# A change to a kernel

A Trainium2 kernel in Tile. Each change is traced through the code before it is run; then its result is given, and at the end why.

## The inputs

From the reference program:

~~~python
D_MODEL = 1024
BATCH = 1
SEQ = 512
DEPTH = 1
MEM_LEN = 256
EPS = 1e-6
MLA_HEADS = 8
Q_LORA = 384
KV_LORA = 256
D_NOPE = 64
D_ROPE = 32
D_QK = D_NOPE + D_ROPE
D_V = 64
MLA_WIDTH = MLA_HEADS * D_V
ROPE_THETA = 10000.0
Q_BLOCK = 128
SSM_GROUPS = 32
SSM_GROUP_CH = 16
SSM_WIDTH = SSM_GROUPS * SSM_GROUP_CH
SSM_STATE = 64
DT_MIN = 1e-3
DT_MAX = 1e-1
X_HEADS = 4
X_HEAD_DIM = 128
X_WIDTH = X_HEADS * X_HEAD_DIM
N_BRANCH = 3
D_FF = 2816
CONV_WIDTH = 3
IN_WIDTH = Q_LORA + KV_LORA + D_ROPE + SSM_WIDTH + X_WIDTH + N_BRANCH * D_MODEL
kernel_name = "hybrid_mla_s5_memxattn_convffn"
~~~

The reference program's inputs, by name, type and shape:

~~~text
x: float32 [1, 512, 1024]
mem: float32 [1, 256, 1024]
positions: int32 [1, 512]
norm_mix_g: float32 [1, 1024]
w_in: float32 [1, 1024, 4768]
q_a_norm_g: float32 [1, 384]
w_q_b: float32 [1, 384, 768]
kv_a_norm_g: float32 [1, 256]
w_kv_b: float32 [1, 256, 1024]
q_norm_g: float32 [1, 96]
k_norm_g: float32 [1, 96]
w_o_mla: float32 [1, 512, 1024]
ssm_lambda_re: float32 [1, 32, 64]
ssm_lambda_im: float32 [1, 32, 64]
ssm_log_dt: float32 [1, 32]
ssm_b_re: float32 [1, 32, 64, 16]
ssm_b_im: float32 [1, 32, 64, 16]
ssm_c_re: float32 [1, 32, 16, 64]
ssm_c_im: float32 [1, 32, 16, 64]
ssm_d: float32 [1, 32, 16]
w_glu: float32 [1, 512, 512]
b_glu: float32 [1, 512]
w_o_ssm: float32 [1, 512, 1024]
mem_norm_g: float32 [1, 1024]
w_mem_kv: float32 [1, 1024, 1024]
xq_norm_g: float32 [1, 128]
xk_norm_g: float32 [1, 128]
w_o_cross: float32 [1, 512, 1024]
b_gate: float32 [1, 3072]
w_out: float32 [1, 1024, 1024]
norm_ffn_g: float32 [1, 1024]
w_up: float32 [1, 1024, 5632]
conv_w: float32 [1, 3, 5632]
conv_b: float32 [1, 5632]
w_down: float32 [1, 2816, 1024]
~~~

## The kernel

This version passes the check below. Parts that the changes do not touch are left out, as marked.

~~~python
from contextlib import ExitStack
import numpy as np
import concourse.bass as bass
import concourse.tile as tile
from concourse import mybir
from concourse._compat import with_exitstack
from concourse.masks import make_identity
F32 = mybir.dt.float32
F32R = mybir.dt.float32r
I32 = mybir.dt.int32
AF = mybir.ActivationFunctionType
ALU = mybir.AluOpType
AX = mybir.AxisListType
D, L, MEM = 1024, 512, 256
KC = D // 128
NT = L // 128
QL, KVL, NOPE, ROPE, DQK, DV, HEADS = 384, 256, 64, 32, 96, 64, 8
SW, XW, XH, XD = 512, 512, 4, 128
DFF = 2816
NFF = DFF // 128
GP = 16
EPS = 1e-6
NK2 = 63
THETA = 10000.0
PV = {}
_o = 0
for _n, _w in (("norm_mix_g", 8), ("q_a_g", 3), ("kv_a_g", 2), ("mem_g", 8), ("b_gate", 24), ("b_glu", 4),
               ("norm_ffn_g", 8), ("conv_w", 132), ("conv_b", 44), ("xq_g", 1), ("xk_g", 1),
               ("q_g", 1), ("k_nope_g", 1), ("inv_freq", 1), ("sign", 1)):
    PV[_n] = _o
    _o += _w
NPV = _o
def _split_bits(v, bits):
    m, e = np.frexp(v)
    return float(np.ldexp(np.floor(m * 2.0 ** bits) / 2.0 ** bits, e))
TWO_PI = 2.0 * np.pi
P1 = _split_bits(TWO_PI, 12)
P2 = _split_bits(TWO_PI - P1, 12)
P3 = float(np.float32(TWO_PI - P1 - P2))
MAGIC = 12582912.0
PI_LO = 3.1415925
@with_exitstack
def hybrid_layer_kernel(ctx, tc, xT, memT, pos, pv, grow, lam, sbc, dcol, wu, wa, wkr, wqb, wkvb, wglu, wxq, wmem,
                        wg, woa, wob, woc, wout, wup, wdn, outT, dbg=None):
    nc = tc.nc
    V, S, P, T = nc.vector, nc.scalar, nc.gpsimd, nc.tensor
    cp = ctx.enter_context(tc.tile_pool(name="const", bufs=1))
    k8p = ctx.enter_context(tc.tile_pool(name="k8", bufs=4))
    k2p = ctx.enter_context(tc.tile_pool(name="k2", bufs=NK2))
    smp = ctx.enter_context(tc.tile_pool(name="sml", bufs=24))
    wrp = ctx.enter_context(tc.tile_pool(name="wr", bufs=3))
    wsp = ctx.enter_context(tc.tile_pool(name="ws", bufs=3))
    psp = ctx.enter_context(tc.tile_pool(name="ps", bufs=1, space=bass.MemoryType.PSUM))
    cnt = [0]
    def nm(b):
        cnt[0] += 1
        return f"{b}_{cnt[0]}"
    def k8(shape, dt=F32, b="k8"):
        return k8p.tile(shape, dt, tag="k8", name=nm(b))
    def k2(shape, dt=F32, b="k2"):
        return k2p.tile(shape, dt, tag="k2", name=nm(b))
    def sml(shape, b="sm"):
        return smp.tile(shape, F32, tag="sml", name=nm(b))
    def sml32(shape, b):
        return smp.tile(shape, F32, tag="s32", name=nm(b), bufs=2)
    def cst(shape, dt=F32, b="c"):
        n = nm(b)
        return cp.tile(shape, dt, tag=n, name=n)
    PSB = {"mm": 3, "sc": 2, "tr": 2, "sm": 1}
    def ps(tag, shape=None):
        return psp.tile(shape or [128, 512], F32, tag=tag, name=nm("ps" + tag), bufs=PSB[tag])
    def tt(out, a, b, op, eng=None):
        (eng or V).tensor_tensor(out, a, b, op=op)
    def mul(out, a, b, eng=None):
        tt(out, a, b, ALU.mult, eng)
    def add(out, a, b, eng=None):
        tt(out, a, b, ALU.add, eng)
    def sub(out, a, b, eng=None):
        tt(out, a, b, ALU.subtract, eng)
    def ts(out, a, s1, s2, o0, o1, eng=None):
        (eng or V).tensor_scalar(out, a, s1, s2, op0=o0, op1=o1)
    def split(hi, lo, src, scale=None):
        if scale is None:
            S.activation(hi, src, AF.Copy)
            sub(lo, src, hi.bitcast(F32))
        else:
            S.activation(hi, src, AF.Copy, scale=scale)
            V.scalar_tensor_tensor(lo, src, scale, hi.bitcast(F32), op0=ALU.mult, op1=ALU.subtract)
    def rsqrt(out, in_, n):
        P.tensor_tensor(out, in_, mhalf[:, :n], op=ALU.pow)
    def bc(ap, shape):
        return ap.to_broadcast(shape)
    def wunit(src, cols):
        r = wrp.tile([128, 1024], F32, tag="wr", name=nm("wr"))
        nc.sync.dma_start(r[:, :cols], src)
        s = wsp.tile([128, 2, 1024], F32R, tag="ws", name=nm("ws"))
        split(s[:, 0, :cols], s[:, 1, :cols], r[:, :cols])
        return s
    def mm3(out, lh, ll, rh, rl, start, stop):
        T.matmul(out, lh, rh, start=start, stop=False)
        T.matmul(out, lh, rl, start=False, stop=False)
        T.matmul(out, ll, rh, start=False, stop=stop)
    pvt = cst([128, NPV], b="pv")
    nc.gpsimd.dma_start(pvt, pv)
    def pc(name, i=0):
        return pvt[:, PV[name] + i:PV[name] + i + 1]
    ones = cst([128, 1], b="ones")
    V.memset(ones, 1.0)
    mhalf = cst([128, 32], b="mhalf")
    V.memset(mhalf, -0.5)
    idt = cst([128, 128], b="idt")
    make_identity(nc, idt)
    idr = cst([128, 128], F32R, b="idr")
    V.tensor_copy(idr, idt)
    mtmp = k2([128, 128], b="mtmp")
    P.memset(mtmp, 0.0)
    P.affine_select(out=mtmp, in_=mtmp, compare_op=ALU.is_ge, fill=-1e30, base=0, pattern=[[-1, 128]],
                    channel_multiplier=1)
    maskr = cst([128, 128], F32R, b="maskr")
    V.tensor_copy(maskr, mtmp)
    xs = [[k2([128, L], F32R, b="xs") for _ in range(KC)] for _ in range(2)]
    acc = k2([128, L], b="accx")
    ups = [ps("mm"), ps("mm"), ps("mm"), ps("sc")]
    us = []
    for kc in range(KC):
        xc = k2([128, L], b="xc")
        nc.sync.dma_start(xc, xT[:, kc])
        if kc % 2 == 0:
            us.append(wunit(wu[:, kc:kc + 2].rearrange("p k n -> p (k n)"), 1024))
        split(xs[0][kc], xs[1][kc], xc, scale=pc("norm_mix_g", kc))
        if kc == 0:
            S.activation(acc, xc, AF.Square)
        else:
            sq = k2([128, L], b="sqx")
            S.activation(sq, xc, AF.Square)
            add(acc, acc, sq, P)
        u = us[kc // 2]
        w = slice((kc % 2) * 512, (kc % 2) * 512 + 512)
        for s in range(4):
            mm3(ups[s], xs[0][kc][:, s::4], xs[1][kc][:, s::4], u[:, 0, w], u[:, 1, w], kc == 0, kc == KC - 1)
    pm = ps("sm")
    for t in range(4):
        T.matmul(pm[:, t:t + 1], acc[:, t * 128:(t + 1) * 128], ones, start=True, stop=True)
        T.matmul(pm[:, 4 + t:5 + t], acc[:, t::4], ones, start=True, stop=True)
    mx = cst([128, 8], b="mx")
    ts(mx, pm[:, :8], 1.0 / D, EPS, ALU.mult, ALU.add)
    rx = cst([128, 8], b="rx")
    rsqrt(rx, mx, 8)
    ex = cst([128, 4], b="ex")
    ts(ex, mx[:, :4], EPS, None, ALU.mult, ALU.bypass)
    def bcast_rows(dst, r):
        pb = ps("mm")
        for t in range(4):
            T.matmul(pb[:, t * 128:(t + 1) * 128], bc(r[:, t:t + 1], [128, 128]), idt, start=True, stop=True)
        V.tensor_copy(dst, pb)
    rB = cp.tile([128, L], F32, tag="rB", name="rB")
    bcast_rows(rB, rx)
    UA = k8([128, GP, 4, 32], b="UA")
    for s in range(4):
        S.activation(UA[:, :, s], ups[s].rearrange("p (g c) -> p g c", c=32), AF.Copy, scale=rx[:, 4 + s:5 + s])
    def reduce_angle(a, k, kh):
        ts(k, a, 1.0 / TWO_PI, MAGIC, ALU.mult, ALU.add)
        ts(k, k, -MAGIC, None, ALU.add, ALU.bypass)
# ... lines 164 to 173 left out
        ts(a, a, PI_LO, -PI_LO, ALU.min, ALU.max)
    def cmul(dr, di, xr, xi, ar, ai, t1, t2, eng):
        mul(t1, xr, ar, eng)
        mul(t2, xi, ai, eng)
        sub(dr, t1, t2, eng)
        mul(t1, xr, ai, eng)
        mul(t2, xi, ar, eng)
        add(di, t1, t2, eng)
    ss = {}
    def ssm_params():
        lm = cst([128, 3, GP], b="lam")
        nc.gpsimd.dma_start(lm, lam)
        dc = cst([32, GP], b="dcol")
        nc.gpsimd.dma_start(dc, dcol)
        lr, li = lm[:, 0], lm[:, 1]
        w = [cst([128, GP], b="sw") for _ in range(15)]
        dt, mag, th, k, kh, sn, cs, ar, ai, er, den, fr, fi, t1, m4 = w
        S.activation(dt, lm[:, 2], AF.Exp)
        mul(mag, lr, dt)
        S.activation(mag, mag, AF.Exp)
        mul(th, li, dt)
        reduce_angle(th, k, kh)
        S.activation(sn, th, AF.Sin)
        S.activation(cs, th, AF.Sin, scale=0.5)
        mul(cs, cs, cs)
        ts(cs, cs, -2.0, 1.0, ALU.mult, ALU.add)
        mul(ar, mag, cs)
        mul(ai, mag, sn)
        ts(er, ar, -1.0, None, ALU.add, ALU.bypass)
        mul(den, lr, lr)
        mul(t1, li, li)
        add(den, den, t1)
        V.reciprocal(den, den)
        mul(fr, er, lr)
        mul(t1, ai, li)
        add(fr, fr, t1)
        mul(fr, fr, den)
        mul(fi, ai, lr)
        mul(t1, er, li)
        sub(fi, fi, t1)
        mul(fi, fi, den)
        mul(m4, mag, mag)
        mul(m4, m4, m4)
        pw = []
        c, sv = cs, sn
        for i in range(8):
            c2, s2 = cst([128, GP], b="pwc"), cst([128, GP], b="pws")
            mul(t1, sv, sv)
            mul(c2, c, c)
            sub(c2, c2, t1)
            mul(t1, c, sv)
            ts(s2, t1, 2.0, None, ALU.mult, ALU.bypass)
            c, sv = c2, s2
            if i >= 1:
                pw.append((c, sv))
        ss.update(ar=ar, ai=ai, fr=fr, fi=fi, m4=m4, dc=dc, pw=pw)
    def gen_ssm():
# ... lines 231 to 235 left out
        t1, t2, cn = bt[:, 4], bt[:, 5], bt[:, 6]
        def b16(x):
            return bc(x.unsqueeze(2), [128, GP, 16])
# ... lines 239 to 243 left out
        t1, t2 = ci, bt[:, 7]
# ... lines 245 to 255 left out
        U = []
        for g in range(4):
            pt = ps("tr", [128, 4, 128])
# ... lines 259 to 262 left out
        yield
        def pad(src, n):
            d = k2([128, 4 * n, 2, 16], b="pad")
            P.memset(d, 0.0)
            for h in range(2):
                S.copy(d[64 * h:64 * h + 64, :, h], src[64 * h:64 * h + 64])
            return d.rearrange("p (g n) h c -> p g n (h c)", n=n)
        yTs = k8([128, 4, L], b="yT")
        ss["y"] = yTs
        for g in range(4):
            gs = slice(4 * g, 4 * g + 4)
            def b3(x, n):
                return bc(x[:, gs].unsqueeze(2), [128, 4, n])
# ... lines 276 to 279 left out
            BT = [k2([128, 4, 128], b="BT") for _ in range(2)]
            for r in range(2):
                pt = ps("tr", [128, 4, 128])
# ... lines 283 to 287 left out
            pk = ps("tr", [128, 4, 128])
# ... lines 289 to 298 left out
            M = k2(sh, b="M")
# ... lines 300 to 303 left out
            E = [k2([128, 4, 128], b="E") for _ in range(2)]
# ... lines 305 to 314 left out
            z = [ps("sc", [128, 4, 128]) for _ in range(2)]
# ... lines 316 to 327 left out
            Y = [a, b]
# ... lines 329 to 333 left out
            X = [k2(zs, b="X") for _ in range(2)]
# ... lines 335 to 345 left out
            py = ps("sc", [128, 4, 128])
            for i in range(4):
                T.matmul(py[:, i], U[g][:, i], M[:, i].rearrange("p t c -> p (t c)"), start=True, stop=False)
                T.matmul(py[:, i], X[0][:, i], Gd[0][:, i].rearrange("p t c -> p (t c)"), start=False, stop=False)
                T.matmul(py[:, i], X[1][:, i], Gd[1][:, i].rearrange("p t c -> p (t c)"), start=False, stop=True)
            yg = k2([128, 4, 4, 32], b="yg")
            S.activation(yg.rearrange("p t g c -> p g t c"), py.rearrange("p g (t c) -> p g t c", c=32),
                         AF.Gelu_apprx_tanh)
            pt = ps("tr")
            for t in range(4):
                T.transpose(pt[:, t * 128:(t + 1) * 128], yg[:, t].rearrange("p g c -> p (g c)"), idt)
            S.copy(yTs[:, g], pt)
            yield
    def dense(w, c0, kn, rhs, out):
        for k in range(kn):
            sl = slice(c0 + k * 128, c0 + k * 128 + 128)
            mm3(out, w[:, 0, sl], w[:, 1, sl], rhs[0][k], rhs[1][k], k == 0, k == kn - 1)
    SB = {}
    def gen_glu():
        ysp = [[k2([128, L], F32R, b="ysp") for _ in range(4)] for _ in range(2)]
        for g in range(4):
            split(ysp[0][g], ysp[1][g], ss["y"][:, g])
        o = [[k2([128, L], F32R, b="ssmo") for _ in range(4)] for _ in range(2)]
        SB["ssm"] = o
        for m2 in range(2):
            u = wunit(wglu[m2], 1024)
            for i in range(2):
                m = 2 * m2 + i
                p = ps("mm")
                dense(u, i * 512, 4, ysp, p)
                sg = k2([128, L], b="sg")
                S.activation(sg, p, AF.Sigmoid, bias=pc("b_glu", m))
                mul(sg, sg, ss["y"][:, m], P)
                split(o[0][m], o[1][m], sg)
            yield
    merged = {}
    def mg(m):
        if m not in merged:
            merged[m] = k2([128, L], b="merged")
        return merged[m]
    def gen_gate(i, sink):
        for m in range(KC):
            p = ps("mm")
            dense(wunit(wg[i * KC + m], 1024), 0, KC, xs, p)
            t = k2([128, L], b="gt")
            mul(t, p, rB)
            o = sink(m)
            S.activation(o, t, AF.Sigmoid, bias=pc("b_gate", i * KC + m))
            yield
    def gen_branch(i, key, w, perm=False, gated=False):
        br = SB[key]
        for m2 in range(4):
            g = {}
            if not gated:
                for j in range(2):
                    m = 2 * m2 + j
                    p = ps("mm")
                    dense(wunit(wg[i * KC + m], 1024), 0, KC, xs, p)
                    t = k2([128, L], b="gt")
                    mul(t, p, rB)
                    S.activation(t, t, AF.Sigmoid, bias=pc("b_gate", i * KC + m))
                    g[m] = t
                    yield
            u = wunit(w[m2], 1024)
            for j in range(2):
                m = 2 * m2 + j
                p = ps("mm")
                dense(u, j * 512, 4, br, p)
                if perm:
                    src = p.rearrange("p (t j) -> p j t", t=4)
                    vw = lambda a: a.rearrange("p (j t) -> p j t", t=4)
                else:
                    src, vw = p, lambda a: a
                if gated:
                    mul(vw(mg(m)), src, vw(mg(m)))
                else:
                    mul(vw(g[m]), src, vw(g[m]))
                    add(mg(m), mg(m), g[m], P)
            yield
    ml = {}
    def gen_stage_a():
        cq = [[k2([128, L], F32R, b="cq") for _ in range(3)] for _ in range(2)]
        ckv = [[k2([128, L], F32R, b="ckv") for _ in range(2)] for _ in range(2)]
        sqb, mcq, mckv, e2 = [cst([128, n], b="st") for n in (20, 4, 4, 4)]
        for m in range(5):
            p = ps("mm")
            dense(wunit(wa[m], 1024), 0, KC, xs, p)
            sq = k2([128, L], b="sq")
            S.activation(sq, p, AF.Square)
            if m < 3:
                split(cq[0][m], cq[1][m], p, scale=pc("q_a_g", m))
            else:
                split(ckv[0][m - 3], ckv[1][m - 3], p, scale=pc("kv_a_g", m - 3))
            pm = ps("sm")
            for t in range(4):
                T.matmul(pm[:, t:t + 1], sq[:, t * 128:(t + 1) * 128], ones, start=True, stop=True)
            V.tensor_copy(sqb[:, 4 * m:4 * m + 4], pm[:, 0:4])
            yield
        ssq = cst([128, 4], b="st")
        V.tensor_reduce(ssq, sqb[:, 0:12].rearrange("p (m t) -> p t m", t=4), axis=AX.X, op=ALU.add)
        V.scalar_tensor_tensor(mcq, ssq, 1.0 / QL, ex, op0=ALU.mult, op1=ALU.add)
        ts(e2, mcq, EPS * DQK, None, ALU.mult, ALU.bypass)
        V.tensor_reduce(ssq, sqb[:, 12:20].rearrange("p (m t) -> p t m", t=4), axis=AX.X, op=ALU.add)
        V.scalar_tensor_tensor(mckv, ssq, 1.0 / KVL, ex, op0=ALU.mult, op1=ALU.add)
        pi = k2([128, L], I32, b="pi")
        nc.gpsimd.dma_start(pi, pos)
        ang, ka, kb = k2([128, L], b="ang"), k2([128, L], b="ka"), k2([128, L], b="kb")
        V.tensor_copy(ang, pi)
        ts(ang, ang, pc("inv_freq"), None, ALU.mult, ALU.bypass)
        reduce_angle(ang, ka, kb)
        tq = k2([128, L], b="tq")
# ... lines 457 to 462 left out
        pt = ps("tr", [128, 4, 128])
# ... lines 464 to 471 left out
        p = ps("mm")
# ... lines 473 to 478 left out
        pt = ps("tr", [128, 4, 128])
# ... lines 480 to 486 left out
        V.tensor_reduce(skr, sqk, axis=AX.X, op=ALU.add)
# ... lines 488 to 493 left out
        mul(ke, ke, ttok)
        Rk = cst([128, 4, 32], b="Rk")
        add(Rk, ke[:, :, 0:32], ke[:, :, 32:64])
        rat, ak, svk, qr = [cst([128, 4], b="st") for _ in range(4)]
        V.reciprocal(rat, mx[:, 0:4])
        mul(rat, rat, mckv)
        mul(ak, rat, skr)
        ts(ak, ak, 1.0 / DQK, None, ALU.mult, ALU.bypass)
        V.scalar_tensor_tensor(ak, mckv, EPS, ak, op0=ALU.mult, op1=ALU.add)
        rsqrt(svk, mckv, 4)
        P.tensor_tensor(qr, rat, phalf[:, :4], op=ALU.pow)
        ml.update(cq=cq, ckv=ckv, e2=e2, ak=ak, svk=svk, qr=qr, Rk=Rk, tq=tq)
        yield
    phalf = cst([128, 4], b="phalf")
    V.memset(phalf, 0.5)
    def softmax(sc, n, scale, width):
        nmx = sml([128, n], b="nmx")
        V.tensor_reduce(nmx, sc, axis=AX.X, op=ALU.max, negate=True)
        nms = sml([128, n], b="nms")
        mul(nms, nmx, scale)
        e = k2([128, n, width], b="e")
        sm = sml([128, n], b="sum")
        for i in range(n):
            S.activation(e[:, i], sc[:, i], AF.Exp, bias=nms[:, i:i + 1], scale=scale[:, i:i + 1],
                         accum_out=sm[:, i:i + 1])
        rc = sml([128, n], b="rc")
        V.reciprocal(rc, sm)
        for i in range(n):
            ts(e[:, i], e[:, i], rc[:, i:i + 1], None, ALU.mult, ALU.bypass)
        return e
    def gen_mla():
        at = [[k2([128, L], F32R, b="at") for _ in range(4)] for _ in range(2)]
        SB["mla"] = at
        cq, ckv, tq = ml["cq"], ml["ckv"], ml["tq"]
        for hp in range(4):
            u = wunit(wkvb[hp], 512)
            kn = k2([128, 4, 128], b="kn")
            vv = [k2([128, 4, 128], F32R, b="vv") for _ in range(2)]
            for t2 in range(2):
                p = ps("mm", [128, 2, 256])
                for ti in range(2):
                    t = 2 * t2 + ti
                    for k in range(2):
                        mm3(p[:, ti], ckv[0][k][:, t * 128:(t + 1) * 128], ckv[1][k][:, t * 128:(t + 1) * 128],
                            u[:, 0, k * 256:k * 256 + 256], u[:, 1, k * 256:k * 256 + 256], k == 0, k == 1)
                S.copy(kn[:, 2 * t2:2 * t2 + 2], p[:, :, 0:128])
                for ti in range(2):
                    t = 2 * t2 + ti
                    split(vv[0][:, t], vv[1][:, t], p[:, ti, 128:256], scale=ml["svk"][:, t:t + 1])
            sq = k2([128, 4, 128], b="sqn")
            mul(sq, kn, kn, P)
            sk = sml([128, 4, 2], b="sk")
            V.tensor_reduce(sk, sq.rearrange("p t (h d) -> p t h d", h=2), axis=AX.X, op=ALU.add)
            mk = sml([128, 4, 2], b="mk")
            V.scalar_tensor_tensor(mk, sk, 1.0 / DQK, bc(ml["ak"].unsqueeze(2), [128, 4, 2]), op0=ALU.mult,
                                   op1=ALU.add)
            nk, nkr = sml([128, 4, 2], b="nk"), sml([128, 4, 2], b="nkr")
            P.tensor_tensor(nk.rearrange("p t h -> p (t h)"), mk.rearrange("p t h -> p (t h)"), mhalf[:, :8],
                            op=ALU.pow)
            mul(nkr, nk, bc(ml["qr"].unsqueeze(2), [128, 4, 2]), P)
            u = wunit(wqb[hp], 768)
            pm = ps("sm")
            qk = []
            for hh in range(2):
                qx = [k2([128, L], F32R, b="qk") for _ in range(4)]
                p = ps("mm")
                dense(u, hh * 384, 3, cq, p)
                sq = k2([128, L], b="sqq")
                S.activation(sq[:96], p[:96], AF.Square)
                for t in range(4):
                    T.matmul(pm[:, hh * 4 + t:hh * 4 + t + 1], sq[:96, t * 128:(t + 1) * 128], ones[:96], start=True,
                             stop=True)
                qf = k2([128, L], b="qf")
                mul(qf, p, tq)
                split(qx[0], qx[1], qf)
                kh = k2([128, 4, 128], b="kh")
                mul(kh[:, :, 0:64], kn[:, :, hh * 64:hh * 64 + 64], bc(nk[:, :, hh:hh + 1], [128, 4, 64]), P)
                for o in (64, 96):
                    mul(kh[:, :, o:o + 32], ml["Rk"], bc(nkr[:, :, hh:hh + 1], [128, 4, 32]), P)
                pt = ps("tr")
                for t in range(4):
                    T.transpose(pt[:, t * 128:(t + 1) * 128], kh[:, t], idt)
                split(qx[2], qx[3], pt)
                qk.append(qx)
                yield
            mq, sc = sml([128, 8], b="mq"), sml([128, 8], b="qsc")
            for hh in range(2):
                add(mq[:, hh * 4:hh * 4 + 4], pm[:, hh * 4:hh * 4 + 4], ml["e2"])
            rsqrt(sc, mq, 8)
            for hh in range(2):
                qh, ql, kh, kl = qk[hh]
                PT = [k8([128, 13, 128], F32R, b="PT") for _ in range(2)]
                for qt in range(4):
                    n = (qt + 1) * 128
                    q = slice(qt * 128, n)
                    p = ps("sc")
                    mm3(p[:, :n], qh[:, q], ql[:, q], kh[:, :n], kl[:, :n], True, False)
                    T.matmul(p[:, qt * 128:n], idr, maskr, start=False, stop=True)
                    e = softmax(p[:, None, :n], 1, sc[:, hh * 4 + qt:hh * 4 + qt + 1], n)
                    pt = ps("tr")
                    for kb in range(qt + 1):
                        T.transpose(pt[:, kb * 128:(kb + 1) * 128], e[:, 0, kb * 128:(kb + 1) * 128], idt)
                    sl = slice(3 * qt, 4 * qt + 1)
                    split(PT[0][:, sl].rearrange("p a b -> p (a b)"), PT[1][:, sl].rearrange("p a b -> p (a b)"),
                          pt[:, :n])
                yield
                po = ps("mm")
                for kb in range(4):
                    sl = slice(4 * kb, 10 + kb, 3)
                    mm3(po[:, kb * 128:], vv[0][:, kb], vv[1][:, kb], PT[0][:, sl], PT[1][:, sl], kb == 0, kb == 3)
                r = slice(hh * 64, hh * 64 + 64)
                split(at[0][hp][r], at[1][hp][r], po[r])
                yield
    xa = {}
    def gen_mem():
        pm = ps("sm")
        am = k2([128, MEM], b="am")
        ms = [[k2([128, 2, MEM], F32R, b="ms") for _ in range(4)] for _ in range(2)]
        for k2_ in range(4):
            mt = k2([128, 2, MEM], b="mt")
            nc.sync.dma_start(mt, memT[:, 2 * k2_:2 * k2_ + 2])
            sqm = k2([128, 2, MEM], b="sqm")
            S.activation(sqm, mt, AF.Square)
            for i in range(2):
                if k2_ + i == 0:
                    P.tensor_copy(am, sqm[:, i])
                else:
                    add(am, am, sqm[:, i], P)
                split(ms[0][k2_][:, i], ms[1][k2_][:, i], mt[:, i], scale=pc("mem_g", 2 * k2_ + i))
        for t in range(2):
            T.matmul(pm[:, t:t + 1], am[:, t * 128:(t + 1) * 128], ones, start=True, stop=True)
        mm_, rm, em = [cst([128, 2], b="st") for _ in range(3)]
        ts(mm_, pm[:, 0:2], 1.0 / D, EPS, ALU.mult, ALU.add)
        rsqrt(rm, mm_, 2)
        ts(em, mm_, EPS * XD, None, ALU.mult, ALU.bypass)
        yield
        kx = [k2([128, XW], b="kx") for _ in range(2)]
        vx = [[k2([128, XW], F32R, b="vx") for _ in range(2)] for _ in range(2)]
        for half in range(2):
            pp = [ps("mm"), ps("mm")]
            for k2_ in range(4):
                u = wunit(wmem[half * 4 + k2_], 1024)
                for i in range(2):
                    k = 2 * k2_ + i
                    w = slice(i * 512, i * 512 + 512)
                    for t in range(2):
                        mm3(pp[t], ms[0][k2_][:, i, t * 128:(t + 1) * 128], ms[1][k2_][:, i, t * 128:(t + 1) * 128],
                            u[:, 0, w], u[:, 1, w], k == 0, k == KC - 1)
                yield
            for t in range(2):
                if half == 0:
                    S.copy(kx[t], pp[t])
                else:
                    split(vx[0][t], vx[1][t], pp[t], scale=rm[:, t:t + 1])
        sk = sml([128, 2, XH], b="skx")
        for t in range(2):
            sq = k2([128, XW], b="sqkx")
            mul(sq, kx[t], kx[t], P)
            V.tensor_reduce(sk[:, t], sq.rearrange("p (h d) -> p h d", h=XH), axis=AX.X, op=ALU.add)
            ts(sk[:, t], sk[:, t], em[:, t:t + 1], None, ALU.add, ALU.bypass)
        nk = sml([128, 2, XH], b="nkx")
        rsqrt(nk.rearrange("p t h -> p (t h)"), sk.rearrange("p t h -> p (t h)"), 8)
        ts(nk, nk, float(np.sqrt(XD)), None, ALU.mult, ALU.bypass)
        for t in range(2):
            kv = kx[t].rearrange("p (h d) -> p h d", h=XH)
            mul(kv, kv, bc(nk[:, t].unsqueeze(2), [128, XH, XD]), P)
        kT = []
        for h2 in range(2):
            pt = ps("tr", [128, 2, MEM])
            for i in range(2):
                for t in range(2):
                    h = 2 * h2 + i
                    T.transpose(pt[:, i, t * 128:(t + 1) * 128], kx[t][:, h * 128:(h + 1) * 128], idt)
            kT.append([k2([128, 2, MEM], F32R, b="kxT") for _ in range(2)])
            split(kT[h2][0], kT[h2][1], pt)
        xa.update(kT=kT, vx=vx)
        yield
    def gen_cross():
        gx = cst([128, 1], b="gx")
        mul(gx, pc("xq_g"), pc("xk_g"))
        ex128 = cst([128, 4], b="ex128")
        ts(ex128, ex, float(XD), None, ALU.mult, ALU.bypass)
        o = [[k2([128, L], F32R, b="xo") for _ in range(XH)] for _ in range(2)]
        SB["cross"] = o
        kT, vx = xa["kT"], xa["vx"]
        for h in range(XH):
            p = ps("mm")
            dense(wunit(wxq[h], 1024), 0, KC, xs, p)
            sq = k2([128, L], b="sqx")
            S.activation(sq, p, AF.Square)
            pm = ps("sm")
            for t in range(4):
                T.matmul(pm[:, t:t + 1], sq[:, t * 128:(t + 1) * 128], ones, start=True, stop=True)
            q = [k2([128, L], F32R, b="xq") for _ in range(2)]
            split(q[0], q[1], p, scale=gx)
            mq, sc = sml([128, 4], b="mqx"), sml([128, 4], b="scx")
            add(mq, pm[:, 0:4], ex128)
            rsqrt(sc, mq, 4)
            yield
            PT = [k8([128, 2, L], F32R, b="PTx") for _ in range(2)]
            kh, kl = kT[h // 2][0][:, h % 2], kT[h // 2][1][:, h % 2]
            for q2 in range(2):
                pscore = ps("sc", [128, 2, MEM])
                for i in range(2):
                    qs = slice((2 * q2 + i) * 128, (2 * q2 + i + 1) * 128)
                    mm3(pscore[:, i], q[0][:, qs], q[1][:, qs], kh, kl, True, True)
                e = softmax(pscore, 2, sc[:, 2 * q2:2 * q2 + 2], MEM)
                pt = ps("tr", [128, 2, 256])
                for mt_ in range(2):
                    for i in range(2):
                        T.transpose(pt[:, mt_, i * 128:(i + 1) * 128], e[:, i, mt_ * 128:(mt_ + 1) * 128], idt)
                split(PT[0][:, :, q2 * 256:(q2 + 1) * 256], PT[1][:, :, q2 * 256:(q2 + 1) * 256], pt)
            yield
            po = ps("mm")
            for mt_ in range(2):
                vs = slice(h * 128, (h + 1) * 128)
                mm3(po, vx[0][mt_][:, vs], vx[1][mt_][:, vs], PT[0][:, mt_], PT[1][:, mt_], mt_ == 0, mt_ == 1)
            split(o[0][h], o[1][h], po)
            yield
    def w_out_ffn():
        ms = [[k2([128, L], F32R, b="mrg") for _ in range(KC)] for _ in range(2)]
        for m in range(KC):
            split(ms[0][m], ms[1][m], mg(m))
        x1, hs = [], [[], []]
        acc2 = k2([128, L], b="acc2")
        for m in range(KC):
            xm = k2([128, L], b="x1")
            nc.sync.dma_start(xm, xT[:, m])
            x1.append(xm)
            p = ps("mm")
            dense(wunit(wout[m], 1024), 0, KC, ms, p)
            add(xm, p, xm)
            for r in range(2):
                hs[r].append(k2([128, L], F32R, b="hs"))
            split(hs[0][m], hs[1][m], xm, scale=pc("norm_ffn_g", m))
            if m == 0:
                S.activation(acc2, xm, AF.Square)
            else:
                sq = k2([128, L], b="sq2")
                S.activation(sq, xm, AF.Square)
                add(acc2, acc2, sq, P)
        pm = ps("sm")
        for t in range(4):
            T.matmul(pm[:, t:t + 1], acc2[:, t * 128:(t + 1) * 128], ones, start=True, stop=True)
        m2, r2 = cst([128, 4], b="st"), cst([128, 4], b="st")
        ts(m2, pm[:, 0:4], 1.0 / D, EPS, ALU.mult, ALU.add)
        rsqrt(r2, m2, 4)
        r2B = cp.tile([128, L], F32, tag="rB", name="r2B")
        bcast_rows(r2B, r2)
        act = [[], []]
        big = [k8([128, 4, L], F32R, b="act") for _ in range(4)]
        for j in range(NFF):
            for r in range(2):
# ... lines 747 to 750 left out
                p = ps("mm")
# ... lines 752 to 762 left out
            mul(y[0], y[0], y[1], P)
            split(act[0][j], act[1][j], y[0])
        for m in range(KC):
            p = ps("mm")
            for k0, kn in ((0, 8), (8, 8), (16, 6)):
                u = wunit(wdn[m, :, k0 * 128:(k0 + kn) * 128], kn * 128)
                for k in range(k0, k0 + kn):
                    sl = slice((k - k0) * 128, (k - k0) * 128 + 128)
                    mm3(p, u[:, 0, sl], u[:, 1, sl], act[0][k], act[1][k], k == 0, k == NFF - 1)
            o = k2([128, L], b="o")
            add(o, p, x1[m])
            nc.sync.dma_start(outT[m], o)
    def adv(g, n=1):
        for _ in range(n):
            if next(g, "end") == "end":
                return False
        return True
    def run(g):
        while adv(g):
            pass
    def chain(*gs):
        for g in gs:
            yield from g
    def weave(*pairs):
        live = list(pairs)
        while live:
            live = [(g, n) for g, n in live if adv(g, n)]
    ssm_params()
    weave((gen_ssm(), 1), (chain(gen_gate(1, mg), gen_mem()), 1))
    weave((gen_cross(), 1), (chain(gen_glu(), gen_branch(1, "ssm", wob, perm=True, gated=True), gen_stage_a()), 1))
    ma, fl = gen_mla(), gen_branch(2, "cross", woc)
    while adv(ma, 2):
        adv(fl)
    run(fl)
    run(gen_branch(0, "mla", woa))
    w_out_ffn()
def _pack(w):
    k, m = w.shape
    return np.ascontiguousarray(
        w.reshape(k // 128, 128, m // 128, 128).transpose(2, 1, 0, 3).reshape(m // 128, 128, k))
def _pairs(p):
    n, q, k = p.shape
    return np.ascontiguousarray(p.reshape(n // 2, 2, q, k).transpose(0, 2, 1, 3).reshape(n // 2, q, 2 * k))
def _rows(w):
    k, n = w.shape
    return np.ascontiguousarray(w.reshape(k // 128, 128, n).transpose(1, 0, 2))
def _cols(v):
    return np.asarray(v).reshape(-1, 128).T
def _layout(inp):
    a = {k: np.asarray(v) for k, v in inp.items()}
# ... lines 813 to 822 left out
    freq = np.concatenate([np.zeros(64, f), inv, inv, inv, inv])
    sign = np.concatenate([np.ones(96, f), -np.ones(16, f), np.ones(16, f)])
    cols = [_cols(w["norm_mix_g"]), _cols(w["q_a_norm_g"]), _cols(w["kv_a_norm_g"]), _cols(w["mem_norm_g"]),
            _cols(w["b_gate"]), _cols(w["b_glu"]), _cols(w["norm_ffn_g"]), _cols(w["conv_w"].reshape(-1)),
# ... lines 827 to 831 left out
    def gpn(v):
        return v.reshape(GP, 2 * 64).T
# ... lines 834 to 863 left out
def kernel(**inputs):
# ... lines 865 to 868 left out
    args = [nc.dram_tensor(k, v.shape, mybir.dt.from_np(v.dtype), kind="ExternalInput").ap()
            for k, v in arrays.items()]
    args.append(nc.dram_tensor("out_0_dram", (KC, 128, L), F32, kind="ExternalOutput").ap())
# ... lines 872 to 877 left out
~~~

## The check

Each version is built for the chip and then run in the instruction-level simulator with its race detector on. The run must end, and the outputs must be finite and agree with the reference within bounds. A version can fail by a data race, a semaphore race, a deadlock, NaN or inf, wrong values, a read of memory that it has not written, or a refusal by the build. The simulator fills memory that was never written with NaN and refuses most reads of bytes that still belong to an earlier tile. Tile gives a tile its slot at its first write; tiles of one tag take their slots in the order in which the code first writes them, while other ready work may be reordered; a deadlock over slots is found when the kernel is built.

## Change 1, to the kernel above

~~~diff
--- before.py
+++ after.py
@@ -20,7 +20,7 @@
 NFF = DFF // 128
 GP = 16
 EPS = 1e-6
-NK2 = 63
+NK2 = 67
 THETA = 10000.0
 PV = {}
 _o = 0
@@ -49,7 +49,7 @@
     k2p = ctx.enter_context(tc.tile_pool(name="k2", bufs=NK2))
     smp = ctx.enter_context(tc.tile_pool(name="sml", bufs=24))
     wrp = ctx.enter_context(tc.tile_pool(name="wr", bufs=3))
-    wsp = ctx.enter_context(tc.tile_pool(name="ws", bufs=3))
+    wsp = ctx.enter_context(tc.tile_pool(name="ws", bufs=2))
     psp = ctx.enter_context(tc.tile_pool(name="ps", bufs=1, space=bass.MemoryType.PSUM))
     cnt = [0]
     def nm(b):
@@ -66,7 +66,7 @@
     def cst(shape, dt=F32, b="c"):
         n = nm(b)
         return cp.tile(shape, dt, tag=n, name=n)
-    PSB = {"mm": 3, "sc": 2, "tr": 2, "sm": 1}
+    PSB = {"mm": 2, "sc": 3, "tr": 2, "sm": 1}
     def ps(tag, shape=None):
         return psp.tile(shape or [128, 512], F32, tag=tag, name=nm("ps" + tag), bufs=PSB[tag])
     def tt(out, a, b, op, eng=None):
@@ -120,7 +120,7 @@
     V.tensor_copy(maskr, mtmp)
     xs = [[k2([128, L], F32R, b="xs") for _ in range(KC)] for _ in range(2)]
     acc = k2([128, L], b="accx")
-    ups = [ps("mm"), ps("mm"), ps("mm"), ps("sc")]
+    ups = [ps("mm"), ps("mm"), ps("sc"), ps("sc")]
     us = []
     for kc in range(KC):
         xc = k2([128, L], b="xc")
@@ -374,15 +374,22 @@
                 p = ps("mm")
                 dense(u, i * 512, 4, ysp, p)
                 sg = k2([128, L], b="sg")
-                S.activation(sg, p, AF.Sigmoid, bias=pc("b_glu", m))
-                mul(sg, sg, ss["y"][:, m], P)
-                split(o[0][m], o[1][m], sg)
+                gate(sg, p, hb("b_glu", m))
+                V.scalar_tensor_tensor(sg, sg, 1.0, ss["y"][:, m], op0=ALU.add, op1=ALU.mult)
+                split(o[0][m], o[1][m], sg, scale=0.5)
             yield
     merged = {}
     def mg(m):
         if m not in merged:
             merged[m] = k2([128, L], b="merged")
         return merged[m]
+    hbias = cst([128, 28], b="hbias")
+    ts(hbias, pvt[:, PV["b_gate"]:PV["b_gate"] + 28], 0.5, None, ALU.mult, ALU.bypass)
+    def hb(name, m):
+        o = PV[name] - PV["b_gate"] + m
+        return hbias[:, o:o + 1]
+    def gate(out, in_, bias):
+        S.activation(out, in_, AF.Tanh, scale=0.5, bias=bias)
     def gen_gate(i, sink):
         for m in range(KC):
             p = ps("mm")
@@ -390,7 +397,7 @@
             t = k2([128, L], b="gt")
             mul(t, p, rB)
             o = sink(m)
-            S.activation(o, t, AF.Sigmoid, bias=pc("b_gate", i * KC + m))
+            gate(o, t, hb("b_gate", i * KC + m))
             yield
     def gen_branch(i, key, w, perm=False, gated=False):
         br = SB[key]
@@ -403,7 +410,7 @@
                     dense(wunit(wg[i * KC + m], 1024), 0, KC, xs, p)
                     t = k2([128, L], b="gt")
                     mul(t, p, rB)
-                    S.activation(t, t, AF.Sigmoid, bias=pc("b_gate", i * KC + m))
+                    gate(t, t, hb("b_gate", i * KC + m))
                     g[m] = t
                     yield
             u = wunit(w[m2], 1024)
@@ -416,10 +423,9 @@
                     vw = lambda a: a.rearrange("p (j t) -> p j t", t=4)
                 else:
                     src, vw = p, lambda a: a
-                if gated:
-                    mul(vw(mg(m)), src, vw(mg(m)))
-                else:
-                    mul(vw(g[m]), src, vw(g[m]))
+                o = vw(mg(m) if gated else g[m])
+                V.scalar_tensor_tensor(o, o, 1.0, src, op0=ALU.add, op1=ALU.mult)
+                if not gated:
                     add(mg(m), mg(m), g[m], P)
             yield
     ml = {}
@@ -521,88 +527,99 @@
         for i in range(n):
             ts(e[:, i], e[:, i], rc[:, i:i + 1], None, ALU.mult, ALU.bypass)
         return e
-    def gen_mla():
-        at = [[k2([128, L], F32R, b="at") for _ in range(4)] for _ in range(2)]
-        SB["mla"] = at
+    def mla_project(hp):
         cq, ckv, tq = ml["cq"], ml["ckv"], ml["tq"]
-        for hp in range(4):
-            u = wunit(wkvb[hp], 512)
-            kn = k2([128, 4, 128], b="kn")
-            vv = [k2([128, 4, 128], F32R, b="vv") for _ in range(2)]
-            for t2 in range(2):
-                p = ps("mm", [128, 2, 256])
-                for ti in range(2):
-                    t = 2 * t2 + ti
-                    for k in range(2):
-                        mm3(p[:, ti], ckv[0][k][:, t * 128:(t + 1) * 128], ckv[1][k][:, t * 128:(t + 1) * 128],
-                            u[:, 0, k * 256:k * 256 + 256], u[:, 1, k * 256:k * 256 + 256], k == 0, k == 1)
-                S.copy(kn[:, 2 * t2:2 * t2 + 2], p[:, :, 0:128])
-                for ti in range(2):
-                    t = 2 * t2 + ti
-                    split(vv[0][:, t], vv[1][:, t], p[:, ti, 128:256], scale=ml["svk"][:, t:t + 1])
-            sq = k2([128, 4, 128], b="sqn")
-            mul(sq, kn, kn, P)
-            sk = sml([128, 4, 2], b="sk")
-            V.tensor_reduce(sk, sq.rearrange("p t (h d) -> p t h d", h=2), axis=AX.X, op=ALU.add)
-            mk = sml([128, 4, 2], b="mk")
-            V.scalar_tensor_tensor(mk, sk, 1.0 / DQK, bc(ml["ak"].unsqueeze(2), [128, 4, 2]), op0=ALU.mult,
-                                   op1=ALU.add)
-            nk, nkr = sml([128, 4, 2], b="nk"), sml([128, 4, 2], b="nkr")
-            P.tensor_tensor(nk.rearrange("p t h -> p (t h)"), mk.rearrange("p t h -> p (t h)"), mhalf[:, :8],
-                            op=ALU.pow)
-            mul(nkr, nk, bc(ml["qr"].unsqueeze(2), [128, 4, 2]), P)
-            u = wunit(wqb[hp], 768)
+        u = wunit(wkvb[hp], 512)
+        kn = k2([128, 4, 128], b="kn")
+        vv = [k2([128, 4, 128], F32R, b="vv") for _ in range(2)]
+        for t2 in range(2):
+            p = ps("mm", [128, 2, 256])
+            for ti in range(2):
+                t = 2 * t2 + ti
+                for k in range(2):
+                    mm3(p[:, ti], ckv[0][k][:, t * 128:(t + 1) * 128], ckv[1][k][:, t * 128:(t + 1) * 128],
+                        u[:, 0, k * 256:k * 256 + 256], u[:, 1, k * 256:k * 256 + 256], k == 0, k == 1)
+            S.copy(kn[:, 2 * t2:2 * t2 + 2], p[:, :, 0:128])
+            for ti in range(2):
+                t = 2 * t2 + ti
+                split(vv[0][:, t], vv[1][:, t], p[:, ti, 128:256], scale=ml["svk"][:, t:t + 1])
+        sq = k2([128, 4, 128], b="sqn")
+        mul(sq, kn, kn, P)
+        sk, mk, nk, nkr = [sml([128, 4, 2], b="nk") for _ in range(4)]
+        V.tensor_reduce(sk, sq.rearrange("p t (h d) -> p t h d", h=2), axis=AX.X, op=ALU.add)
+        V.scalar_tensor_tensor(mk, sk, 1.0 / DQK, bc(ml["ak"].unsqueeze(2), [128, 4, 2]), op0=ALU.mult, op1=ALU.add)
+        rsqrt(nk.rearrange("p t h -> p (t h)"), mk.rearrange("p t h -> p (t h)"), 8)
+        mul(nkr, nk, bc(ml["qr"].unsqueeze(2), [128, 4, 2]), P)
+        yield
+        u = wunit(wqb[hp], 768)
+        mq, sc = sml([128, 8], b="mq"), sml([128, 8], b="qsc")
+        qk = []
+        for hh in range(2):
+            qx = [k2([128, L], F32R, b="qk") for _ in range(4)]
+            p = ps("mm")
+            dense(u, hh * 384, 3, cq, p)
+            sq = k2([128, L], b="sqq")
+            S.activation(sq[:96], p[:96], AF.Square)
             pm = ps("sm")
-            qk = []
-            for hh in range(2):
-                qx = [k2([128, L], F32R, b="qk") for _ in range(4)]
-                p = ps("mm")
-                dense(u, hh * 384, 3, cq, p)
-                sq = k2([128, L], b="sqq")
-                S.activation(sq[:96], p[:96], AF.Square)
-                for t in range(4):
-                    T.matmul(pm[:, hh * 4 + t:hh * 4 + t + 1], sq[:96, t * 128:(t + 1) * 128], ones[:96], start=True,
-                             stop=True)
-                qf = k2([128, L], b="qf")
-                mul(qf, p, tq)
-                split(qx[0], qx[1], qf)
-                kh = k2([128, 4, 128], b="kh")
-                mul(kh[:, :, 0:64], kn[:, :, hh * 64:hh * 64 + 64], bc(nk[:, :, hh:hh + 1], [128, 4, 64]), P)
-                for o in (64, 96):
-                    mul(kh[:, :, o:o + 32], ml["Rk"], bc(nkr[:, :, hh:hh + 1], [128, 4, 32]), P)
-                pt = ps("tr")
-                for t in range(4):
-                    T.transpose(pt[:, t * 128:(t + 1) * 128], kh[:, t], idt)
-                split(qx[2], qx[3], pt)
-                qk.append(qx)
-                yield
-            mq, sc = sml([128, 8], b="mq"), sml([128, 8], b="qsc")
-            for hh in range(2):
-                add(mq[:, hh * 4:hh * 4 + 4], pm[:, hh * 4:hh * 4 + 4], ml["e2"])
-            rsqrt(sc, mq, 8)
+            for t in range(4):
+                T.matmul(pm[:, t:t + 1], sq[:96, t * 128:(t + 1) * 128], ones[:96], start=True, stop=True)
+            add(mq[:, hh * 4:hh * 4 + 4], pm[:, 0:4], ml["e2"])
+            qf = k2([128, L], b="qf")
+            mul(qf, p, tq)
+            split(qx[0], qx[1], qf)
+            if hh == 1:
+                rsqrt(sc, mq, 8)
+            kh = k2([128, 4, 128], b="kh")
+            mul(kh[:, :, 0:64], kn[:, :, hh * 64:hh * 64 + 64], bc(nk[:, :, hh:hh + 1], [128, 4, 64]), P)
+            for o in (64, 96):
+                mul(kh[:, :, o:o + 32], ml["Rk"], bc(nkr[:, :, hh:hh + 1], [128, 4, 32]), P)
+            pt = ps("tr")
+            for t in range(4):
+                T.transpose(pt[:, t * 128:(t + 1) * 128], kh[:, t], idt)
+            split(qx[2], qx[3], pt)
+            qk.append(qx)
+            yield
+        ml[hp] = (vv, qk, sc)
+    def mla_attend(hp):
+        vv, qk, sc = ml[hp]
+        at = [k2([128, L], F32R, b="at") for _ in range(2)]
+        SB.setdefault("mla", ([], []))
+        for r in range(2):
+            SB["mla"][r].append(at[r])
+        PT = [[k8([128, 13, 128], F32R, b="PT") for _ in range(2)] for _ in range(2)]
+        for qt in range(4):
+            n = (qt + 1) * 128
+            q = slice(qt * 128, n)
+            sl = slice(3 * qt, 4 * qt + 1)
             for hh in range(2):
                 qh, ql, kh, kl = qk[hh]
-                PT = [k8([128, 13, 128], F32R, b="PT") for _ in range(2)]
-                for qt in range(4):
-                    n = (qt + 1) * 128
-                    q = slice(qt * 128, n)
-                    p = ps("sc")
-                    mm3(p[:, :n], qh[:, q], ql[:, q], kh[:, :n], kl[:, :n], True, False)
-                    T.matmul(p[:, qt * 128:n], idr, maskr, start=False, stop=True)
-                    e = softmax(p[:, None, :n], 1, sc[:, hh * 4 + qt:hh * 4 + qt + 1], n)
-                    pt = ps("tr")
-                    for kb in range(qt + 1):
-                        T.transpose(pt[:, kb * 128:(kb + 1) * 128], e[:, 0, kb * 128:(kb + 1) * 128], idt)
-                    sl = slice(3 * qt, 4 * qt + 1)
-                    split(PT[0][:, sl].rearrange("p a b -> p (a b)"), PT[1][:, sl].rearrange("p a b -> p (a b)"),
-                          pt[:, :n])
+                p = ps("sc")
+                mm3(p[:, :n], qh[:, q], ql[:, q], kh[:, :n], kl[:, :n], True, False)
+                T.matmul(p[:, qt * 128:n], idr, maskr, start=False, stop=True)
+                e = softmax(p[:, None, :n], 1, sc[:, hh * 4 + qt:hh * 4 + qt + 1], n)
+                pt = ps("tr")
+                for kb in range(qt + 1):
+                    T.transpose(pt[:, kb * 128:(kb + 1) * 128], e[:, 0, kb * 128:(kb + 1) * 128], idt)
+                split(PT[hh][0][:, sl].rearrange("p a b -> p (a b)"), PT[hh][1][:, sl].rearrange("p a b -> p (a b)"),
+                      pt[:, :n])
+            yield
+        for hh in range(2):
+            po = ps("mm")
+            for kb in range(4):
+                sl = slice(4 * kb, 10 + kb, 3)
+                mm3(po[:, kb * 128:], vv[0][:, kb], vv[1][:, kb], PT[hh][0][:, sl], PT[hh][1][:, sl], kb == 0, kb == 3)
+            r = slice(hh * 64, hh * 64 + 64)
+            split(at[0][r], at[1][r], po[r])
+            yield
+    def gen_mla():
+        yield from mla_project(0)
+        for hp in range(4):
+            g = mla_project(hp + 1) if hp < 3 else iter(())
+            for i, _ in enumerate(mla_attend(hp)):
+                if 1 <= i <= 3:
+                    next(g, None)
                 yield
-                po = ps("mm")
-                for kb in range(4):
-                    sl = slice(4 * kb, 10 + kb, 3)
-                    mm3(po[:, kb * 128:], vv[0][:, kb], vv[1][:, kb], PT[0][:, sl], PT[1][:, sl], kb == 0, kb == 3)
-                r = slice(hh * 64, hh * 64 + 64)
-                split(at[0][hp][r], at[1][hp][r], po[r])
+            for _ in g:
                 yield
     xa = {}
     def gen_mem():
@@ -713,7 +730,7 @@
     def w_out_ffn():
         ms = [[k2([128, L], F32R, b="mrg") for _ in range(KC)] for _ in range(2)]
         for m in range(KC):
-            split(ms[0][m], ms[1][m], mg(m))
+            split(ms[0][m], ms[1][m], mg(m), scale=0.5)
         x1, hs = [], [[], []]
         acc2 = k2([128, L], b="acc2")
         for m in range(KC):
@@ -788,12 +805,9 @@
         while live:
             live = [(g, n) for g, n in live if adv(g, n)]
     ssm_params()
-    weave((gen_ssm(), 1), (chain(gen_gate(1, mg), gen_mem()), 1))
-    weave((gen_cross(), 1), (chain(gen_glu(), gen_branch(1, "ssm", wob, perm=True, gated=True), gen_stage_a()), 1))
-    ma, fl = gen_mla(), gen_branch(2, "cross", woc)
-    while adv(ma, 2):
-        adv(fl)
-    run(fl)
+    weave((gen_ssm(), 1), (chain(gen_stage_a(), gen_gate(1, mg)), 1))
+    weave((chain(gen_mem(), gen_cross()), 1), (chain(gen_glu(), gen_branch(1, "ssm", wob, perm=True, gated=True)), 1))
+    weave((gen_mla(), 2), (gen_branch(2, "cross", woc), 1))
     run(gen_branch(0, "mla", woa))
     w_out_ffn()
 def _pack(w):
~~~

### Trace

1. The hunks, in order.
 - `NK2` 63 to 67: k2 pool, 2 KiB slots.
 - `ws` bufs 3 to 2: 8 KiB slots, used by `wunit`.
 - `PSB`: mm 3 to 2, sc 2 to 3.
 - `ups`: two mm and two sc banks.
 - `gen_glu`: Sigmoid becomes `gate` (Tanh), then `scalar_tensor_tensor`, then `split` with `scale=0.5`.
 - New `hbias` [128,28], `hb`, `gate`.
 - `gen_gate` and `gen_branch`: tanh gates, product as `(o + 1) * src`.
 - `gen_mla` split into `mla_project`, `mla_attend` and a driver; four PT tiles at once; `pm` per head; `at` per pair.
 - `w_out_ffn`: `scale=0.5` on merged.
 - Schedule: `gen_stage_a` moves to the first weave, `gen_mem` to the second beside `gen_glu` and `gen_branch(1)`; `gen_mla` woven with branch 2.

2. Space. k2 grows by 4 × 2048 = 8192 B and ws shrinks by 2 × 1024 × 4 = 8192 B. They cancel. `hbias` adds 112 B before padding. The full total cannot be formed, since constants in `gen_stage_a` are left out, and the growth is small. PSUM: 2 + 3 + 2 + 1 = 8 banks, each tile 2 KiB, which fills the eight banks exactly.

3. Gate arithmetic. sigmoid(x) = (1 + tanh(x/2)) / 2. `S.activation(out, in_, AF.Tanh, scale=0.5, bias=bias)` computes func(scale·in + bias) as the Trainium skill gives it for ScalarE, with bias 0.5·b from `hbias`. `b_gate` is 24 wide and `b_glu` follows it, so `hb("b_glu", m)` is column 24 + m, at most 27. `hbias` is written by VectorE after the `pv` load, before any generator runs. GLU: (tanh + 1)·y, halved in `split`, whose two forms take 0.5 as an immediate. Merged: branches 1, 2 and 0 each carry a factor 2, removed once in `w_out_ffn`. Each `scalar_tensor_tensor` in `gen_branch` has one PSUM input (`src`) and one SBUF input, so the limit of one PSUM tensor input holds. Values agree.

4. `ups` at the start. sc holds two, mm two. `bcast_rows` then asks for a third mm tile, whose slot is `ups[0]`'s. Does that block? `ups[0]` is freed by the `UA` activation, which needs only `rx`, from `pm` in the sm bank. Nothing in that path needs `pb`, so the slot comes free.

5. k2 in the third weave. Kept: xs 16, merged 8, cq 6, ckv 4, tq 1, xo 8 = 43. Take hp = 1, `i` = 2: this is yield 3 + 6 + 3 = 12, in trip 6, after five branch advances, so `g` holds 2. `at` of hp 0 holds 2. vv and qk of hp 1 hold 10. Project of hp 2 holds kn 1, vv 2 and qx 4. Sum 43 + 2 + 2 + 10 + 7 = 64, under 67. At hp = 2, `i` = 2, ckv is already dead, `at` is 4 and `g` is 2: 62. Both fit.

6. The MLA driver. `mla_project` has three yields, taken at `i` = 1, 2, 3; `for _ in g` then runs the tail that sets `ml[hp]` before `mla_attend(hp + 1)` reads it. PT takes all four k8 slots per pair; the next pair's PT tiles come after the previous pair's `po` matmuls in code, so they can be freed. `pm` in the single sm bank is read by `add` before the next `ps("sm")`.

7. k2 in the second weave. Kept 35 (xs, merged, cq, ckv, tq), `ms` 8, `ysp` 8, `ssmo` 6, `sg` 1 = 58 in trip 2. It fits. The first weave depends on left-out lines of `gen_ssm`.

8. mm banks in the second weave. `gen_mem` runs `pp = [ps("mm"), ps("mm")]` and accumulates over `for k2_ in range(4)` with a `yield` after each; `pp` is read only after the fourth, by `S.copy(kx[t], pp[t])`. With mm at 2, `pp` holds every mm slot across those yields. What runs between them?
 - Trip 1: `gen_mem` reaches its first yield with no mm tile. `gen_glu` does m2 = 0 with two mm tiles, both freed by their `gate` reads.
 - Trip 2: `gen_mem` does `wunit(wmem[0])` and first-writes pp[0] and pp[1]. `gen_glu` does `wunit(wglu[1])`, then `p = ps("mm")` and `dense(u, 0, 4, ysp, p)`.
 - Trip 3: `wunit(wmem[1])`; branch 1 then `wunit(wob[0])` and `ps("mm")`.
 - Trip 4: `wunit(wmem[2])`; then `wob[1]`.

9. Can later `gen_mem` work be reordered ahead of the blocked `p`? Its remaining matmuls into these two `pp` tiles allocate no mm tile, so for mm alone they could run first. They need ws tiles, and ws has 2 slots, first written in code order: wmem[0], wglu[1], wmem[1], wob[0], wmem[2].
 - wmem[0] occupies one slot and is freed by its matmuls.
 - wglu[1] occupies the other. Only the `dense` calls of m = 2 and 3 read it, and the first of them waits for an mm slot.
 - wmem[1] takes wmem[0]'s slot, is used and freed.
 - wob[0] takes that slot. Its readers write a later mm tile, behind the `gen_glu` ones.
 - wmem[2] finds both slots held.

10. The cycle, closed: glu's `p` needs pp[0] or pp[1] released; that needs the copies to `kx`; those need the k2_ = 2 and 3 matmuls; those need wmem[2] in ws; that needs wglu[1] or wob[0] freed; wglu[1] is freed only by the matmul into glu's `p`. wob[0] waits for a later mm tile. The `wr` pool with three slots does not help, since `split` must write ws. Before the change `gen_mem` ran in the first weave after `gen_gate(1, mg)` in the same chain, beside `gen_ssm`, whose printed PSUM tiles are tr and sc, so nothing printed asked for mm between its yields.

11. Weighing. The arithmetic, k2 count and MLA split hold on the printed lines. The mm and ws cycle does not depend on timing: both tags are filled in code order, so every schedule arrives there, and the build should find it before any simulation. The forecast is a deadlock over slots, at `gen_mem` woven with `gen_glu`.

Verdict before the run: it deadlocks (chance of passing: 4 in 100).

### Result

The version deadlocked.

~~~text
DeadlockException: Deadlock detected!
Tile psmm_375_1952 (needed by I-1953, InstMatmult from kernel.py::100) is waiting for a slot of tag 'mm' of pool 'ps' (bufs=2); all of that tag's slots are held by psmm_369_1928, psmm_370_1929.
Tile ws_386_2040 (needed by I-2041, InstActivation from kernel.py::84) is waiting for a slot of tag 'ws' of pool 'ws' (bufs=2); all of that tag's slots are held by ws_374_1949, ws_382_2007.
Tile wr_393_2105 (needed by I-2106, InstDMACopy from kernel.py::95) is waiting for a slot of tag 'wr' of pool 'wr' (bufs=3); all of that tag's slots are held by wr_385_2038, wr_387_2055, wr_391_2088.
If the tiles on a line above must be live at the same time, raise bufs= for their tag or give some of them another tag.
  line 886, in kernel: with tile.TileContext(nc) as tc:
~~~

## Trying a fix

Steps 8 to 10 found this. `psmm_369_1928` and `psmm_370_1929` are `pp`; `psmm_375_1952` is the `p` of `gen_glu`; `ws_386_2040` is wmem[2], behind wglu[1] (`ws_374_1949`) and wob[0] (`ws_382_2007`). `pp` needs banks that its weave partner never requests; sc supplies them.

~~~diff
--- before.py
+++ after.py
@@ -648,5 +648,5 @@
         vx = [[k2([128, XW], F32R, b="vx") for _ in range(2)] for _ in range(2)]
         for half in range(2):
-            pp = [ps("mm"), ps("mm")]
+            pp = [ps("sc"), ps("sc")]
             for k2_ in range(4):
                 u = wunit(wmem[half * 4 + k2_], 1024)
~~~

Neither `gen_glu` nor the gated `gen_branch` uses sc, and `gen_cross` starts after `gen_mem` ends. Two `pp` tiles fit its three slots, and the second half waits only for copies or splits of the first. Thus `gen_glu` gets mm and releases ws. PSUM stays at eight banks, and k2 lifetimes in code order are unchanged: 63 at the first trip, 64 in the third weave, under 67. Left-out FFN lines and total SBUF remain the risk, a small one. Chance of passing: 87 in 100.

The patched version passed the check.

The pass confirms that moving `pp` to sc removes the circular wait; the patched version was not run on a chip. The patch cures the fault, keeps all of change 1 and gives up no weave overlap, only two sc slots while `pp` lives. Mending `PSB` to three mm would undo a line. "63 at the first trip" is false: in code order 56, then 58 in trip 2. "copies or splits": the first half has copies only.

## Why change 1 failed

The deciding rule is the one stated with the check: tiles of one tag are first written, and so get their slots, in code order. Before the change mm had three slots, and `gen_mem` came after `gen_gate(1, mg)` in the chain woven with `gen_ssm`, whose printed PSUM tags are "tr" and "sc".

On a chip. The build stops while the instructions are being ordered, so no program exists and nothing reaches a chip.

The trace in hindsight. Steps 8 to 10 decided it, and they hold. The remark that `wr` does not help is borne out, since the message lists wr as full too.

The k2 counts recompute: 43 + 2 + 2 + 10 + 7 = 64, then 62, and 58 for the second weave. Step 5 leaves out short-lived tiles such as `e` and `qf`, which in code order are dead by the end of the step it counts. The patched version leaves the pool sizes alone and passes, which settles for the check the doubts of steps 2 to 7 on space, gates, `ups` and the MLA driver. No second fault was named. Step 7's remark on the first weave and step 10's on `gen_ssm` rest partly on left-out lines.

To carry over. When a change lowers a tag's bufs or weaves generators differently, list for each `yield` the tiles still held across it. If they fill a tag, check whether the work emitted next asks for that tag while holding slots, here of `ws`, that the holder needs to finish.
